# A change to a kernel

A Trainium2 kernel in raw Bass. Each change is traced through the code before it is run; then its result is given, and at the end why.

## The inputs

From the reference program:

~~~python
D_MODEL = 1024
BATCH = 1
SEQ = 1024
DEPTH = 1
DEC_BATCH = 8
DEC_SEQ = 8
PAST_LEN = 4096
PAGE_SIZE = 128
A_HEADS = 6
A_HEAD_DIM = 64
A_WIDTH = A_HEADS * A_HEAD_DIM
DECAY_LORA = 64
ICLR_LORA = 64
GATE_LORA = 128
A_COLS = 3 * A_WIDTH + DECAY_LORA + ICLR_LORA + GATE_LORA
B_HEADS = 6
B_NOPE_DIM = 64
B_ROPE_DIM = 32
B_V_DIM = 64
B_WIDTH = B_HEADS * B_V_DIM
KV_RANK = 256
ROPE_BASE = 10000.0
B_COLS = B_HEADS * (B_NOPE_DIM + B_ROPE_DIM) + KV_RANK + B_ROPE_DIM
Q_BLOCK = 128
C_GROUPS = 4
C_GROUP_DIM = 64
C_WIDTH = C_GROUPS * C_GROUP_DIM
POOL_WINDOWS = (2, 4, 8, 16)
POOL_PREFIX = 15
IN_COLS = A_COLS + B_COLS + C_WIDTH
D_FF = 2816
CONV_WIDTH = 3
NORM_EPS = 1e-6
GN_EPS = A_HEAD_DIM * 1e-5
kernel_name = 'hymba_rwkv7_mla_pool_convglu_step'
~~~

The reference program's inputs, by name, type and shape:

~~~text
x_prompt: float32 [1, 1024, 1024]
x_sample: float32 [8, 8, 1024]
cache_kv_latent: float32 [1, 320, 128, 256]
cache_k_rope: float32 [1, 320, 128, 32]
page_table: int32 [8, 32]
state_wkv: float32 [1, 8, 6, 64, 64]
state_shift: float32 [1, 8, 1408]
state_pool: float32 [1, 8, 15, 256]
state_conv: float32 [1, 8, 2, 2816]
norm_mix_g: float32 [1, 1024]
w_in: float32 [1, 1024, 2528]
mu_shift: float32 [1, 1408]
decay_w0: float32 [1, 384]
decay_w2: float32 [1, 64, 384]
iclr_a0: float32 [1, 384]
iclr_a2: float32 [1, 64, 384]
gate_g2: float32 [1, 128, 384]
k_k: float32 [1, 384]
k_a: float32 [1, 384]
r_k: float32 [1, 6, 64]
lnx_w: float32 [1, 384]
lnx_b: float32 [1, 384]
kv_norm_g: float32 [1, 256]
w_uk: float32 [1, 256, 6, 64]
w_uv: float32 [1, 256, 6, 64]
pool_w: float32 [1, 4, 64, 64]
pool_scale: float32 [1, 256]
w_out: float32 [1, 1024, 1024]
norm_ffn_g: float32 [1, 1024]
w_up: float32 [1, 1024, 5632]
conv_w: float32 [1, 3, 2816]
conv_b: float32 [1, 2816]
w_down: float32 [1, 2816, 1024]
norm_final_g: float32 [1024]
~~~

## The kernel

This version passes the check below. Parts that the changes do not touch are left out, as marked.

~~~python
from contextlib import ExitStack
import numpy as np
import concourse.bass as bass
from concourse import mybir
ALU = mybir.AluOpType
ACT = mybir.ActivationFunctionType
AX_X = mybir.AxisListType.X
AX_XY = mybir.AxisListType.XY
F32 = mybir.dt.float32
F32R = mybir.dt.float32r
I32 = mybir.dt.int32
P = 128
D = 1024
KD = D // P
SEQ = 1024
NB = 8
TS = 8
NS = NB * TS
T = SEQ + NS
TT = (T + P - 1) // P
TPAD = TT * P
# ... lines 22 to 25 left out
HD = 64
AW = H * HD
A_COLS = 3 * AW + 256
A_TILES = A_COLS // P
RANK = 256
ROPE = 32
# ... lines 32 to 37 left out
SCALE = float(HD + ROPE) ** -0.5
# ... lines 39 to 41 left out
NEG = -1e30
# ... lines 43 to 76 left out
        same, near = u // chunk == v // chunk, u // block == v // block
# ... lines 78 to 102 left out
    newmask = np.where(new, 0.0, NEG).astype(f).reshape(P, NB // 2 * NS)
# ... lines 104 to 109 left out
def build(nc, I, outs, upto="all"):
# ... lines 111 to 113 left out
    with ctx:
        def sb(name, words, dt=F32, parts=P):
            return ctx.enter_context(nc.sbuf_tensor(name, [parts, words], dt))
        stage_sems = []
        def sem(name):
            stage_sems.append(nc.alloc_semaphore(name))
            return stage_sems[-1]
# ... lines 121 to 131 left out
        banks8 = ctx.enter_context(nc.psum_tensor("bank", [P, 8 * 512], F32))
        PS = [banks8[:, 512 * i:512 * (i + 1)] for i in range(8)]
# ... lines 134 to 139 left out
        RK_ = RM + 1632
        WORK = 15296
# ... lines 142 to 152 left out
        work = lay("work", RK_, WORK)
# ... lines 154 to 168 left out
        ident, ones = C("ident"), C("ones")
        at = [0]
# ... lines 171 to 184 left out
        ckv_new = piece(RANK + ROPE)[0:NS, :]
        new_t = piece(RANK + ROPE)[0:NS, :]
# ... lines 187 to 200 left out
            def take(self, n):
                self.at += n
                assert self.at <= WORK, self.at
                return work[:, self.at - n:self.at]
# ... lines 205 to 210 left out
        cw = Carve()
# ... lines 212 to 386 left out
        cw = Carve()
        ckv = cw.take(2 * T).rearrange("p (k t) -> p k t", k=2)
        rp = cw.take(2 * T).rearrange("p (k t) -> p k t", k=2)
# ... lines 390 to 553 left out
        cw = Carve(mla_end)
# ... lines 555 to 572 left out
        spare = actA[:, 0:3 * T]
# ... lines 574 to 581 left out
        with nc.Block() as block:
            @block.sync
            def _(sp):
# ... lines 585 to 599 left out
                for i in range(0, TT - 1, 4):
                    sp.wait_ge(n_cp, i + 4)
                    rows = slice(i * P, (i + 4) * P)
# ... lines 603 to 610 left out
            def _(act):
                nc.scalar.activation(sqc, ckv, ACT.Square).then_inc(c_sq, 1)
                for c, (t0, n) in enumerate(CH):
                    act.wait_ge(c_sum, c + 1)
                    nc.scalar.activation(rinv[:, t0:t0 + n], PS[c][:, 0:n], ACT.Sqrt, bias=epsc[:, 0:1],
                                         scale=1.0 / RANK).then_inc(c_rt, 1)
                act.wait_ge(po_t, 4)
                for q, n in enumerate((30, 120, 120, 99)):
                    dst = po_nat[0:n, q] if q < 3 else sh_nat[0:n, :]
                    nc.scalar.copy(dst, PS[6][0:n, q * P:q * P + P]).then_inc(po_cp, 1)
                for m in range(2):
                    for c, (t0, n) in enumerate(CH):
                        act.wait_ge(pool_mm, 3 * m + c + 1)
                        nc.scalar.activation(mixT[:, 6 + m, t0:t0 + n], PS[(3, 0)[m] + c][:, 0:n], ACT.Copy,
                                             scale=vec("pool_scale", m)).then_inc(pool_cp, 1)
                for i in range(8):
                    act.wait_ge(v_mm, i + 1)
                    nc.scalar.copy(vnat[:, i], PS[i % 2][:, 0:AW]).then_inc(v_cp, 1)
            @block.gpsimd
            def _(pool):
                nc.gpsimd.memset(pool_w, 0.0).then_inc(s_pw0, 1)
                pool.wait_ge(s_cs, 16)
                for j, (a, c) in enumerate(rope_jobs):
# ... lines 634 to 640 left out
                    nc.gpsimd.tensor_tensor(rp[0:m, a, t0:t0 + n], rp[0:m, a, t0:t0 + n], rot_sin[0:m, t0:t0 + n],
                                            ALU.add).then_inc(r_done, 1)
            @block.vector
            def _(dve):
                dve.wait_ge(s_cs, 16)
                for c, (t0, n) in enumerate(CH):
                    dve.wait_ge(c_rt, c + 1)
                    dve.reciprocal(rinv[:, t0:t0 + n], rinv[:, t0:t0 + n]).then_inc(c_ri, 1)
# ... lines 649 to 661 left out
                for i in range(TT):
# ... lines 663 to 665 left out
                    if i == TT - 1:
                        dve.tensor_copy(ckv_new, PS[6 + i % 2][0:n, 0:RANK + ROPE]).then_inc(n_cp, 1)
            @block.tensor
            def _(pe):
# ... lines 670 to 674 left out
                for q, src in enumerate((po_p, po_s[:, 0:120], po_s[:, 120:240], shift_out)):
# ... lines 676 to 678 left out
                    pe.transpose(PS[6][0:n, q * P:q * P + P], src, ident).then_inc(po_t, 1)
# ... lines 680 to 719 left out
                for i in range(TT):
# ... lines 721 to 723 left out
                        pe.wait_ge(n_cp, i - 1)
                    for k in range(2):
                        pe.transpose(PS[6 + i % 2][0:n, k * P:(k + 1) * P], ckv[:, k, i * P:i * P + n], ident)
                    pe.transpose(PS[6 + i % 2][0:n, 256:288], rp[64:96, 1, i * P:i * P + n],
                                 ident[64:96, 64:96]).then_inc(n_t, 1)
        if upto == "latent":
# ... lines 730 to 744 stand in the diff
        kv_rows = I["cache_kv_latent"][0].rearrange("n (p r) c -> (n p) (r c)", r=4)
        kr_rows = I["cache_k_rope"][0].rearrange("n (p r) c -> (n p) (r c)", r=8)
        s_pg, s_nm, s_ra = (nc.alloc_semaphore("page_table_in"), nc.alloc_semaphore("tables_in"),
                            nc.alloc_semaphore("row_numbers_set"))
        s_k = [[nc.alloc_semaphore(f"rows_in{f}{i}") for i in range(NL)] for f in range(2)]
        s_kr2 = [nc.alloc_semaphore(f"rope_rows_in{i}") for i in range(NL)]
        def step_of(j):
            return j // NG * NPT + j % NG // 2
        def gather_latents(pool, j, f):
            x, g = loads[j]
            b = x + NX * f
            pool.indirect_dma_start(kslot[2 * (j % NL) + f], None, kv_rows,
                                    bass.IndirectOffsetOnAxis(row_at[:, b, g:g + 1], 0)).then_inc(s_k[f][j % NL], 16)
        def gather_ropes(pool, j):
            x, g = loads[j]
            pool.indirect_dma_start(krr[j % NL], None, kr_rows,
                                    bass.IndirectOffsetOnAxis(rope_at[:, x, g:g + 1], 0)).then_inc(s_kr2[j % NL], 16)
        new_stage()
        cw = Carve(mla_end + 8 * AW)
        qcat = [cw.take(SEQ) for _ in range(4)]
        stat_a = cw.take(4 * 48).rearrange("p (a i) -> p a i", a=4)
        diag = [cw.take(P) for _ in range(2)]
        rope_part = [d[:, 0:NX * NG].bitcast(I32).rearrange("p (x g) -> p x g", x=NX) for d in diag]
        s_rb = nc.alloc_semaphore("rope_rows_by_half")
        kcat = [spare[:, j * SEQ:(j + 1) * SEQ] for j in range(3)] + [kslot[4]]
        prob = [wring[:, j * SEQ:(j + 1) * SEQ] for j in range(2)] + [kslot[5]]
        probT = [wring[:, (4 + j) * 512:(5 + j) * 512] for j in range(4)]
        pairs = [(m, i) for m in range(3) for i in range(8)]
        NQ = len(pairs)
# ... lines 774 to 805 left out
        def copy_weights(eng_copy, eng, u, f):
# ... lines 807 to 811 left out
            eng_copy(probT[2 * (u % 2) + f][:, 0:n], PS[4 + f][:, 0:n]).then_inc(p_cp[f], 1)
# ... lines 813 to 815 left out
        def rope_keys(eng, pair):
            eng.memset(qcat[2 * pair + 1][0:ROPE, :], 0.0)
            eng.memset(kcat[2 * pair + 1][0:ROPE, :], 0.0)
            for f in range(2):
                o = (64, 32)[f]
                ins = eng.tensor_copy(kcat[2 * pair + f][o:o + ROPE, :], rp[64:96, 1, 0:SEQ])
            ins.then_inc(s_kr[pair], 1)
        with nc.Block() as block:
            @block.sync
            def _(sp):
                sp.dma_start(key_heads, I["c_heads"][:, :, 0:32]).then_inc(s_kh, 16)
                sp.dma_start(pages, I["page_table"].rearrange("b n -> (b n)").partition_broadcast(P)).then_inc(s_pg, 16)
                for m in range(3):
                    if m >= 2:
                        sp.wait_ge(sc_mm, 16 * (m - 1))
                    for f in range(2):
                        h = 2 * m + f
                        dst = qcat[2 * (m % 2) + f]
                        r = HD * f
                        sp.dma_start(dst[r:r + HD, :], qn[r:r + HD, m, 0:SEQ]).then_inc(s_q[m % 2], 16)
                        r = ROPE * (h % 4)
                        o = (64, 32)[f]
                        sp.dma_start(dst[o:o + ROPE, :], rp[r:r + ROPE, h // 4, 0:SEQ]).then_inc(s_q[m % 2], 16)
                    if m == 1:
                        rows_are_out(sp)
                        sp.dma_start(newmask, I["c_newmask"].rearrange("q (x c) -> q x c", x=NX)).then_inc(s_nm, 16)
            @block.gpsimd
            def _(pool):
# ... lines 844 to 846 left out
                for r in range(4):
                    rows = slice(32 * r, 32 * r + 32)
# ... lines 849 to 873 left out
            def _(pe):
                def take(use):
                    for kind, x in freed_by[use]:
                        if kind == "keys":
                            pe.wait_ge(keys_cp, 4 * (x + 1))
                        else:
                            pe.wait_ge(p_exp, x + 1)
# ... lines 881 to 952 left out
            def _(dve):
                def softmax_max(it):
                    (m, i), f = pairs[it // 2], it % 2
                    w = (i + 1) * P
                    bank = [PS[b] for b in banks_of["item", it]]
                    dve.wait_ge(sc_mm, it + 1)
                    own = bank[-1][:, (i % 4) * P:(i % 4) * P + P]
                    dve.tensor_tensor(own, own, C("causal"), ALU.add).then_inc(sc_masked, 1)
                    n_max = sum(1 + pairs[j // 2][1] // 4 for j in range(it))
                    if w > 512:
                        dve.tensor_reduce(stat_a[:, 0, it:it + 1], bank[0][:, :], AX_X, ALU.max).then_inc(sc_max, 1)
# ... lines 964 to 968 left out
                    if a:
                        ins = dve.tensor_scalar(stat_a[:, 0, it:it + 1], stat_a[:, 0, it:it + 1],
                                                stat_a[:, 1, it:it + 1], -SCALE, ALU.max, ALU.mult)
                    else:
                        ins = dve.tensor_scalar(stat_a[:, 0, it:it + 1], stat_a[:, 0, it:it + 1], -SCALE, None,
                                                ALU.mult)
                    ins.then_inc(sc_bias, 1)
                def recips(q):
# ... lines 977 to 979 left out
                    if pairs[q][1] >= 4:
                        dve.tensor_tensor(stat_a[:, 1, two], stat_a[:, 1, two], src, ALU.add).then_inc(p_sum, 1)
                        dve.wait_ge(p_sum, sum(1 for _, i in pairs[:q + 1] if i >= 4))
                        src = stat_a[:, 1, two]
                    dve.reciprocal(stat_a[:, 3, two], src).then_inc(p_rec, 2)
# ... lines 985 to 1009 left out
            def _(act):
                def copy_keys(m):
                    for half, b in enumerate(banks_of["keys", m]):
                        act.wait_ge(keys_mm, 2 * m + half + 1)
                        for f in range(2):
                            rows = slice(HD * f, HD * f + HD)
                            nc.scalar.copy(kcat[2 * (m % 2) + f][rows, 512 * half:512 * half + 512],
                                           PS[b][rows, :]).then_inc(keys_cp, 1)
                def weights(it):
# ... lines 1019 to 1023 left out
                    for j, b in enumerate(banks_of["item", it]):
                        n = min(512, w - 512 * j)
                        ins = nc.scalar.activation(prob[it % 3][:, 512 * j:512 * j + n], PS[b][:, 0:n], ACT.Exp,
                                                   bias=stat_a[:, 0, it:it + 1], scale=SCALE,
                                                   accum_out=stat_a[:, 2 - j, it:it + 1])
                    ins.then_inc(p_exp, 1)
# ... lines 1030 to 1032 left out
                for q in range(NQ):
# ... lines 1034 to 1037 left out
                    for n, u in enumerate(units_of[q]):
                        copy_weights(nc.scalar.copy, act, u, 1)
# ... lines 1040 to 1043 left out
        new_stage()
        QN = NX * P
        KB = RANK // 32 + 1
        cw = Carve(WORK - KB * QN)
        q_blk = cw.take(KB * QN).rearrange("p (b x f c) -> p b x f c", b=KB, x=NX, f=2)
        w_uk_b = wring[:, 0:3 * 4 * RANK].rearrange("p (m b q c) -> p m b q c", m=3, b=KB - 1, q=4)
        o_t = spare[:, 0:2 * QN].rearrange("p (k q) -> p k q", k=2)
        s_q0, wu_t, wu_cp, ql_mm, s_nt = (
            sem("queries_cleared"), sem("w_uk_turned"), [sem(f"w_uk_blocks_copied{m}") for m in range(3)], sem("q_lat_ready"),
            sem("new_keys_turned"))
        def by_half(ap, h):
            return ap.rearrange("p (x f c) -> p f x c", x=NX, f=2)[:, :, :, h * TS:(h + 1) * TS]
        def of_sample(ap):
            return ap.rearrange("p (f x t) -> p f x t", f=2, x=NX)
        with nc.Block() as block:
            def pool_scaled(dst, src, by):
                return nc.gpsimd.tensor_scalar(dst, src, by, None, ALU.mult)
            def dve_scaled(dst, src, by):
                return nc.vector.tensor_scalar(dst, src, by, None, ALU.mult)
            def rope_queries(eng_copy, groups):
                for h in range(H):
                    r0 = ROPE * (h % 4)
                    for g in groups:
                        dst = q_blk[ROPE * g:ROPE * (g + 1), KB - 1, :, :, h * TS:(h + 1) * TS]
                        eng_copy(dst.rearrange("p x f c -> p f x c"), of_sample(rp[r0:r0 + ROPE, h // 4, SEQ:T]), SCALE)
            def latent_queries(eng_copy, h):
                src = PS[h].rearrange("p (b f x t) -> p b f x t", b=KB - 1, f=2, x=NX)
                for f in range(2):
                    eng_copy(q_blk[:, 0:KB - 1, :, f, h * TS:(h + 1) * TS], src[:, :, f], SCALE)
            def spread_w(eng_copy, m):
                src = PS[7 - m][:, 0:RANK].rearrange("p (b c) -> p b c", b=KB - 1)
# ... lines 1075 to 1080 stand in the diff
            @block.tensor
            def _(pe):
                for m in range(3):
                    for k in range(2):
                        pe.transpose(PS[7 - m][:, k * P:(k + 1) * P],
                                     w_uk[:, k, m * P:(m + 1) * P], ident).then_inc(wu_t, 1)
                for m in range(3):
                    pe.wait_ge(wu_cp[m], 1)
                    for b in range(KB - 1):
                        for f in range(2):
                            r = slice(HD * f, HD * f + HD)
                            last = pe.matmul(PS[2 * m + f][:, b * NS:(b + 1) * NS],
# ... lines 1093 to 1096 left out
            def _(dve):
# ... lines 1098 to 1100 left out
                dve.transpose(new_t, ckv_new).then_inc(s_nt, 1)
# ... lines 1102 to 1105 left out
            def _(act):
                act.wait_ge(wu_t, 4)
                spread_w(nc.scalar.copy, 1).then_inc(wu_cp[1], 1)
                rope_queries(nc.scalar.mul, (0, 1))
# ... lines 1110 to 1112 left out
        if upto == "queries":
            return
        new_stage()
        cw = Carve()
        KT = 4 * RANK + P
        NK = 3
        key_t = cw.take(NK * 2 * KT).rearrange("p (s c) -> p s c", s=NK)
# ... lines 1120 to 1129 stand in the diff
        LAST = NPT - 1
        (k_t, ds_mm, ds_mask, ds_max, ds_run, dp_exp, dp_fade, dp_t, dp_cp, do_mm, d_acc, d_sum) = (
# ... lines 1132 to 1144 stand in the diff
        s_w2, s_hd = nc.alloc_semaphore("lora_in"), nc.alloc_semaphore("head_sums_in")
        p_kk, pss_mm, p_rn0, p_rt, p_rr = (
            sem("keys_squared"), sem("key_norms_summed"), sem("key_norms_clamped"), sem("key_norms_root"),
            sem("key_norms_inverse"))
        ring_free = 3 + (len(loads) - 1 - 3) // NL * NL
        def loads_of(s):
            x, g = steps[s]
# ... lines 1152 to 1168 stand in the diff
                sp.dma_start(w_uv2, I["w_uv"][0].rearrange("(k p) h d -> p k (h d)", p=P)).then_inc(s_uv, 16)
                sp.wait_ge(do_mm, load_done(ring_free))
                sp.dma_start(w2[0:64], I["decay_w2"][0]).then_inc(s_w2, 16)
                sp.dma_start(w2[64:128], I["iclr_a2"][0]).then_inc(s_w2, 16)
                sp.dma_start(heads_in, I["c_heads"]).then_inc(s_hd, 16)
# ... lines 1174 to 1180 stand in the diff
                        pool.wait_ge(k_t, j - NL + 1)
                    gather_ropes(pool, j)
                    if j >= NL:
                        pool.wait_ge(do_mm, load_done(j - NL))
                    for f in range(2):
                        gather_latents(pool, j, f)
            @block.tensor
            def _(pe):
                def rope_scores(x, both):
                    for q in range(4):
                        rows = slice(32 * q, 32 * q + 32)
                        for f in range(2):
                            for n in range(2):
                                keys = both[rows, n, ROPE_T:].rearrange("p (t f c) -> p f t c", t=8, f=2)[:, f]
                                out = PS[q][HD * f:HD * f + HD, n * P:(n + 1) * P]
                                last = pe.matmul(out.rearrange("p (r c u) -> p u r c", r=4, u=2),
# ... lines 1197 to 1267 stand in the diff
                    for c in range(3):
                        last = pe.matmul(PS[7][32 * c:32 * c + 32, 0:384], key_heads[:, m],
# ... lines 1270 to 1276 stand in the diff
                    if g == 1 and x >= 1:
                        pe.wait_ge(dp_cp, s)
                        turn_joined(x - 1)
                    if s >= 1:
# ... lines 1281 to 1286 stand in the diff
                pe.wait_ge(j_cp, NX)
                pe.wait_ge(s_uv, 16)
                for h in range(H):
                    r = HD * (h % 2)
                    for k in range(2):
                        rhs = by_half(o_t[:, k], h)
                        last = pe.matmul(of_sample(PS[h % 2][r:r + HD, (h // 2) * NS:(h // 2 + 1) * NS]),
# ... lines 1294 to 1296 left out
            def _(dve):
                def turn_keys(j):
                    if j >= NK:
                        dve.wait_ge(ds_mm, step_of(j - NK) + 1)
                    for f in range(2):
                        at_ = f * 4 * RANK
                        dve.wait_ge(s_k[f][j % NL], 16 * (j // NL + 1))
# ... lines 1304 to 1353 stand in the diff
                                  ALU.mult)
                k_a = vecs[:, VEC["k_a"][0]:VEC["k_a"][0] + 3]
# ... lines 1356 to 1367 stand in the diff
                        add_part(s - 1)
                    if s == 1:
                        dve.wait_ge(p_rt, 1)
                        dve.reciprocal(norms[0:96], norms[0:96]).then_inc(p_rr, 1)
                add_part(NSTEP - 1)
                dve.wait_ge(y_mm, 1)
                for h in range(H):
                    r = HD * (h % 2)
                    dve.tensor_copy(mixT[r:r + HD, 3 + h // 2, SEQ:T],
# ... lines 1377 to 1405 stand in the diff
                        ins = nc.scalar.copy(o_t[:, k, x * P:(x + 1) * P], PS[5][:, k * P:(k + 1) * P])
                    ins.then_inc(j_cp, 1)
                for m in range(3):
                    nc.scalar.activation(key_sq[m], sT[:, 3 + m], ACT.Square, scale=vec("k_k", m)).then_inc(p_kk, 1)
# ... lines 1410 to 1415 stand in the diff
                        copy_joined(x - 1)
                    exps(s)
                    copy_weights(s)
                copy_joined(NX - 1)
        if upto == "decode":
            return
        new_stage()
        cw = Carve()
        AR = cw.take(3 * TT * 2 * P).rearrange("p (m i w t) -> p m i w t", m=3, i=TT, w=2)
        loop_base = cw.at
        fresh, lg = (cw.take(TPAD) for _ in range(2))
        assert cw.at <= NORMS
        cw = Carve(NORMS + 384)
        cum, dec, icl, kkn = (cw.take(TPAD) for _ in range(4))
        k2 = res[:, 6 * TPAD:7 * TPAD]
        prod, di = wring[:, 1248:1248 + TPAD], wring[:, 1248 + TPAD:1248 + 2 * TPAD]
# ... lines 1432 to 1444 left out
        with nc.Block() as block:
# ... lines 1446 to 1449 left out
            def _(act):
                def lora(m, w, dst):
                    for c, (t0, n) in enumerate(tch):
                        act.wait_ge(z_mm, 6 * m + 3 * w + c + 1)
                        nc.scalar.activation(dst[:, t0:t0 + n], PS[3 * w + c][:, 0:n], ACT.Tanh, scale=0.5,
                                             bias=halves[:, 3 * w + m:3 * w + m + 1]).then_inc(p_tw, 1)
                def decay_gates(m):
# ... lines 1457 to 1461 left out
                    nc.scalar.activation(x, x, ACT.Identity, bias=ones[:, 0:1]).then_inc(p_t1, 1)
                def key_gates(m):
# ... lines 1464 to 1467 left out
                    nc.scalar.activation(k2s[m % 2], icls[m % 2], ACT.Identity, scale=halves[:, 6 + m:7 + m],
                                         bias=halves[:, 9 + m:10 + m]).then_inc(p_k2, 1)
                def decays(m):
# ... lines 1471 to 1474 left out
                    nc.scalar.activation(decs[m % 2], cums[m % 2], ACT.Exp, scale=DECAY / 2).then_inc(p_ex, 1)
                    nc.scalar.activation(dis[m % 2], cums[m % 2], ACT.Exp, scale=-DECAY / 2).then_inc(p_ex, 1)
# ... lines 1477 to 1489 left out
            def _(pe):
                def gates(m, w):
                    rows = slice(64 * w, 64 * w + 64)
# ... lines 1493 to 1500 left out
                for m in range(3):
                    for c, (t0, n) in enumerate(tch):
# ... lines 1503 to 1505 left out
                        rows = slice(32 * c, 32 * c + 32)
# ... lines 1507 to 1604 left out
        cw = Carve(loop_base)
# ... lines 1606 to 1647 left out
        for i, what, _ in all_ops:
# ... lines 1649 to 2077 left out
        cw = Carve(loop_base)
# ... lines 2079 to 2219 left out
        cw = Carve(KD * T)
# ... lines 2221 to 2244 left out
        LAST = len(stream)
# ... lines 2246 to 2258 left out
        cw = Carve(2 * G * T)
# ... lines 2260 to 2702 left out
~~~

## The check

Each version is built for the chip and then run in the instruction-level simulator with its race detector on. The run must end, and the outputs must be finite and agree with the reference within bounds. A version can fail by a data race, a semaphore race, a deadlock, NaN or inf, wrong values, a read of memory that it has not written, or a refusal by the build. The simulator fills memory that was never written with NaN and refuses most reads of bytes that still belong to an earlier tile.

## Change 1, to the kernel above

~~~diff
--- before.py
+++ after.py
@@ -730,15 +730,15 @@
             return
         NX = NB // 2
         NG = NPAGE // 4
-        NPT = NG // 2 + 1
+        NPT = NG // 2
         NL = 6
         EARLY = 2
         loads = [(x, g) for x in range(NX) for g in range(NG)]
         kslot = [res[:, i * 1024:(i + 1) * 1024] for i in range(6)]
         kslot += [wring[:, i * 1024:(i + 1) * 1024] for i in range(4)]
-        kslot += [work[:, 7680 + i * 1024:7680 + (i + 1) * 1024] for i in range(2)]
+        kslot += [work[:, 7936 + i * 1024:7936 + (i + 1) * 1024] for i in range(2)]
         krr = [res[:, 6144 + i * 2 * P:6144 + (i + 1) * 2 * P] for i in range(5)]
-        krr += [work[:, 9728:9728 + 2 * P]]
+        krr += [work[:, 9984:9984 + 2 * P]]
         pages = res[:, 7424:7680].bitcast(I32)
         row_at = spare[:, 3200:3264].bitcast(I32).rearrange("p (b g) -> p b g", b=NB)
         newmask = res[:, 7680:7936].rearrange("p (x c) -> p x c", x=NX)
@@ -1075,6 +1075,9 @@
                 return eng_copy(w_uk_b[:, m], src.unsqueeze(2).broadcast_to([P, KB - 1, 4, 32]))
             @block.gpsimd
             def _(pool):
+                for f in range(2):
+                    gather_latents(pool, EARLY, f)
+                gather_ropes(pool, EARLY)
                 nc.gpsimd.memset(q_blk[:, :, :, :, H * TS:HD], 0.0).then_inc(s_q0, 1)
                 pool.wait_ge(s_q0, 1)
                 rope_queries(pool_scaled, (2, 3))
@@ -1120,10 +1123,14 @@
         ROPE_T = 2 * 4 * RANK
         pr = spare[:, 2 * QN:2 * QN + 1024]
         prT = spare[:, 2 * QN + 1024:2 * QN + 2048]
-        o_nat = cw.take(2 * RANK).rearrange("p (s c) -> p s c", s=2)
-        neg_mx, run, sums, fade, total = (cw.take(NX * NPT).rearrange("p (x g) -> p x g", x=NX) for _ in range(5))
-        tot = cw.take(NX)
-        assert cw.at <= 7680 and 9728 + 2 * P <= WORK - KB * QN, cw.at
+        o_nat = cw.take(NX * RANK).rearrange("p (x c) -> p x c", x=NX)
+        state_at = 2 * QN + 2048
+        neg_mx, run, sums, fade, total = (
+            spare[:, state_at + i * NX * (NPT + 1):state_at + (i + 1) * NX * (NPT + 1)].rearrange("p (x g) -> p x g", x=NX)
+            for i in range(5))
+        tot = spare[:, state_at + 5 * NX * (NPT + 1):state_at + 5 * NX * (NPT + 1) + NX]
+        assert state_at + 5 * NX * (NPT + 1) + NX <= 3200
+        assert cw.at <= 7936 and 9984 + 2 * P <= WORK - KB * QN, cw.at
         w_uv2 = res[:, 7936:8704].rearrange("p (k c) -> p k c", k=2)
         steps = [(x, g) for x in range(NX) for g in range(NPT)]
         NSTEP = len(steps)
@@ -1132,13 +1139,16 @@
             sem("keys_turned"), sem("dscores_ready"), sem("dscores_masked"), sem("dscores_max"),
             sem("running_max"), sem("dweights_ready"), sem("fades_ready"), sem("dweights_turned"),
             sem("dweightsT_copied"), sem("dparts_ready"), sem("dparts_added"), sem("weight_sums_added"))
+        h_mm, h_mask, h_run, h_exp, h_t, h_cp, h_o, h_acc = (
+            sem("new_scores_ready"), sem("new_scores_masked"), sem("new_scores_max"), sem("new_weights_ready"),
+            sem("new_weights_turned"), sem("new_weightsT_copied"), sem("new_parts_ready"), sem("new_parts_written"))
         s_uv = sem("w_uv_in")
         j_rec, j_t, j_cp, j_ready = sem("sums_recip"), sem("joined_turned"), sem("joined_copied"), sem("joined")
         y_mm = sem("decode_values_ready")
-        NORMS = 9728 + 2 * P
+        NORMS = 9984 + 2 * P
         norms = work[:, NORMS:NORMS + 384]
         assert NORMS + 384 <= WORK - KB * QN
-        key_sq = [spare[:, 0:TPAD], spare[:, TPAD:2 * TPAD], work[:, 7680:7680 + TPAD]]
+        key_sq = [spare[:, 0:TPAD], spare[:, TPAD:2 * TPAD], work[:, 7936:7936 + TPAD]]
         w2 = wring[:, 0:AW]
         g2 = wring[:, AW:2 * AW]
         heads_in = wring[:, 768:1248].rearrange("p (m c) -> p m c", m=3)
@@ -1152,17 +1162,13 @@
             j = x * NG + 2 * g
             return sorted((j, j + 1), key=lambda i: i % NK)
         def parts_done(s):
-            x, g = steps[s]
-            return x * (NG + 1) + (2 * g + 2 if g < LAST else NG + 1)
+            return 2 * s + 2
         def load_done(j):
-            return j // NG * (NG + 1) + j % NG + 1
-        def fades(s):
-            x, g = steps[s]
-            return x * LAST + g
+            return j + 1
         def scores_of(s):
-            n, w = (4, 2 * P) if steps[s][1] < LAST else (2, 32)
-            by_bank = banks8[:, 0:n * 512].rearrange("p (q w) -> p q w", q=n)
-            return by_bank[:, :, 0:w]
+            return banks8[:, 0:4 * 512].rearrange("p (q w) -> p q w", q=4)[:, :, 0:2 * P]
+        new_scores = banks8[:, 4 * 512:6 * 512].rearrange("p (q w) -> p q w", q=2)[:, :, 0:NX * 32]
+        new_scores = new_scores.rearrange("p q (x c) -> p x q c", x=NX)
         with nc.Block() as block:
             @block.sync
             def _(sp):
@@ -1174,7 +1180,7 @@
                 sp.dma_start(g2, I["gate_g2"][0]).then_inc(s_w2, 16)
             @block.gpsimd
             def _(pool):
-                for j in range(EARLY, len(loads)):
+                for j in range(EARLY + 1, len(loads)):
                     if j == NL - 1:
                         pool.wait_ge(pss_mm, 1)
                     if j >= NL:
@@ -1197,71 +1203,78 @@
                                                  q_blk[rows, KB - 1, x, f, :], keys, start=False, stop=True,
                                                  skip_group_check=True)
                     return last
+                def new_token_scores():
+                    for x in range(NX):
+                        for b in range(KB):
+                            for q in range(2):
+                                rows = slice(32 * q, 32 * q + 32)
+                                for f in range(2):
+                                    last = pe.matmul(PS[4 + q][HD * f:HD * f + HD, 32 * x:32 * x + 32],
+                                                     q_blk[rows, b, x, f, :], new_t[rows, 32 * b:32 * b + 32],
+                                                     start=(b == 0), stop=(b == KB - 1), skip_group_check=True)
+                    last.then_inc(h_mm, 1)
+                def turn_new_weights():
+                    pe.wait_ge(h_exp, NX)
+                    pe.wait_ge(p_rn0, 1)
+                    for x in range(NX):
+                        last = pe.transpose(PS[6][0:NS, x * P:(x + 1) * P], pr[:, x * NS:(x + 1) * NS], ident)
+                    last.then_inc(h_t, 1)
+                def new_token_values():
+                    pe.wait_ge(h_cp, 1)
+                    for x in range(NX):
+                        pe.matmul(PS[7 - x // 2][:, x % 2 * RANK:(x % 2 + 1) * RANK], prT[0:NS, x * P:(x + 1) * P],
+                                  ckv_new[:, 0:RANK], start=True, stop=True).then_inc(h_o, 1)
                 def dscores(s):
                     x, g = steps[s]
                     if s >= 1:
                         pe.wait_ge(dp_exp, s)
-                    if g < LAST:
-                        a, b_ = (j % NK for j in loads_of(s))
-                        pe.wait_ge(k_t, max(loads_of(s)) + 1)
-                        both = key_t[:, a:b_ + 1:b_ - a]
-                    for b in range(KB):
-                        if g < LAST and b == KB - 1:
-                            last = rope_scores(x, both)
-                            break
-                        for q in range(4 if g < LAST else 2):
+                    a, b_ = (j % NK for j in loads_of(s))
+                    pe.wait_ge(k_t, max(loads_of(s)) + 1)
+                    both = key_t[:, a:b_ + 1:b_ - a]
+                    for b in range(KB - 1):
+                        for q in range(4):
                             rows = slice(32 * q, 32 * q + 32)
                             for f in range(2):
                                 out = PS[q][HD * f:HD * f + HD, 0:2 * P]
-                                if g < LAST:
-                                    keys = both[rows, :, f * 4 * RANK:(f + 1) * 4 * RANK].rearrange("p j (r c) -> p j r c", r=4)
-                                    keys = keys[:, :, :, 32 * b:32 * b + 32]
-                                    out = out.rearrange("p (j r c) -> p j r c", j=2, r=4)
-                                else:
-                                    keys, out = new_t[rows, 32 * b:32 * b + 32], out[:, 0:32]
-                                last = pe.matmul(out, q_blk[rows, b, x, f, :], keys, start=(b == 0),
-                                                 stop=(b == KB - 1), skip_group_check=True)
-                    last.then_inc(ds_mm, 1)
+                                keys = both[rows, :, f * 4 * RANK:(f + 1) * 4 * RANK]
+                                keys = keys.rearrange("p j (r c) -> p j r c", r=4)[:, :, :, 32 * b:32 * b + 32]
+                                pe.matmul(out.rearrange("p (j r c) -> p j r c", j=2, r=4), q_blk[rows, b, x, f, :],
+                                          keys, start=(b == 0), stop=False, skip_group_check=True)
+                    rope_scores(x, both).then_inc(ds_mm, 1)
                 def turn_weights(s):
                     pe.wait_ge(dp_exp, s + 1)
                     if s >= 1:
                         pe.wait_ge(dp_cp, s)
-                    if steps[s][1] < LAST:
-                        for r in range(8):
-                            last = pe.transpose(PS[4 + r // 4][:, (r % 4) * P:(r % 4 + 1) * P],
-                                                pr[:, r * P:(r + 1) * P], ident)
-                    else:
-                        last = pe.transpose(PS[4][0:NS, 0:P], pr[:, 0:NS], ident)
+                    for r in range(8):
+                        last = pe.transpose(PS[4 + r // 4][:, (r % 4) * P:(r % 4 + 1) * P],
+                                            pr[:, r * P:(r + 1) * P], ident)
                     last.then_inc(dp_t, 1)
                 def dvalues(s):
                     x, g = steps[s]
                     bank = PS[6 + s % 2]
                     pe.wait_ge(dp_cp, s + 1)
-                    if s == 1:
-                        pe.wait_ge(p_rn0, 1)
+                    if s == 0:
+                        pe.wait_ge(h_acc, 2)
                     if s >= 2:
                         pe.wait_ge(d_acc, s - 1)
-                    if g < LAST:
-                        for n in range(2):
-                            j = x * NG + 2 * g + n
-                            at_ = loads_of(s).index(j) * 512
-                            for r in range(4):
-                                for f in range(2):
-                                    rows = kslot[2 * (j % NL) + f]
-                                    col = at_ + r * P + HD * f
-                                    last = pe.matmul(bank[HD * f:HD * f + HD, 0:RANK], prT[:, col:col + HD],
-                                                     rows[:, r * RANK:(r + 1) * RANK], start=(n == 0 and r == 0),
-                                                     stop=(n == 1 and r == 3), skip_group_check=True)
-                            last.then_inc(do_mm, 1)
-                    else:
-                        pe.matmul(bank[:, 0:RANK], prT[0:NS, 0:P], ckv_new[:, 0:RANK], start=True,
-                                  stop=True).then_inc(do_mm, 1)
+                    for n in range(2):
+                        j = x * NG + 2 * g + n
+                        at_ = loads_of(s).index(j) * 512
+                        for r in range(4):
+                            for f in range(2):
+                                rows = kslot[2 * (j % NL) + f]
+                                col = at_ + r * P + HD * f
+                                last = pe.matmul(bank[HD * f:HD * f + HD, 0:RANK], prT[:, col:col + HD],
+                                                 rows[:, r * RANK:(r + 1) * RANK], start=(n == 0 and r == 0),
+                                                 stop=(n == 1 and r == 3), skip_group_check=True)
+                        last.then_inc(do_mm, 1)
                 def turn_joined(x):
                     pe.wait_ge(j_ready, x + 1)
                     for k in range(2):
                         last = pe.transpose(PS[5][:, k * P:(k + 1) * P],
-                                            o_nat[:, x % 2, k * P:(k + 1) * P], ident)
+                                            o_nat[:, x, k * P:(k + 1) * P], ident)
                     last.then_inc(j_t, 1)
+                new_token_scores()
                 pe.wait_ge(s_kh, 16)
                 for m in range(3):
                     pe.wait_ge(p_kk, m + 1)
@@ -1270,7 +1283,6 @@
                                          key_sq[m][:, 384 * c:384 * c + 384], start=(m == 0), stop=(m == 2),
                                          skip_group_check=True)
                 last.then_inc(pss_mm, 1)
-                pe.wait_ge(s_nm, 16)
                 for s in range(NSTEP):
                     x, g = steps[s]
                     dscores(s)
@@ -1281,6 +1293,9 @@
                         dvalues(s - 1)
                     if g == 1 and x >= 1:
                         pe.wait_ge(j_cp, x)
+                    if s == 0:
+                        turn_new_weights()
+                        new_token_values()
                     turn_weights(s)
                 dvalues(NSTEP - 1)
                 turn_joined(NX - 1)
@@ -1304,50 +1319,54 @@
                         dve.transpose(key_t[:, j % NK, at_:at_ + 4 * RANK], kslot[2 * (j % NL) + f])
                     dve.wait_ge(s_kr2[j % NL], 16 * (j // NL + 1))
                     dve.transpose(key_t[:, j % NK, ROPE_T:], krr[j % NL]).then_inc(k_t, 1)
+                def new_tokens_max():
+                    dve.wait_ge(h_mm, 1)
+                    dve.tensor_tensor(new_scores, new_scores, newmask.rearrange("p x (q c) -> p x q c", q=2), ALU.add
+                                      ).then_inc(h_mask, 1)
+                    dve.wait_ge(h_mask, 1)
+                    dve.tensor_reduce(run[:, :, 0], new_scores, AX_XY, ALU.max, negate=True).then_inc(h_run, 1)
+                def new_token_parts():
+                    dve.wait_ge(h_exp, NX)
+                    dve.tensor_copy(total[:, :, 0], sums[:, :, 0]).then_inc(d_sum, 1)
+                    for i in range(2):
+                        dve.wait_ge(h_o, 2 * i + 2)
+                        dve.tensor_copy(o_nat[:, 2 * i:2 * i + 2].rearrange("p x c -> p (x c)"), PS[7 - i]
+                                        ).then_inc(h_acc, 1)
                 def softmax_max(s):
                     x, g = steps[s]
                     dve.wait_ge(ds_mm, s + 1)
-                    src = scores_of(s)
-                    if g == LAST:
-                        dve.tensor_tensor(src, src, newmask[:, x].rearrange("p (q c) -> p q c", q=2), ALU.add
-                                          ).then_inc(ds_mask, 1)
-                        dve.wait_ge(ds_mask, x + 1)
-                    if g == 0:
-                        dve.tensor_reduce(run[:, x, 0:1], src, AX_XY, ALU.max, negate=True).then_inc(ds_run, 1)
-                        return
-                    dve.tensor_reduce(neg_mx[:, x, g:g + 1], src, AX_XY, ALU.max, negate=True).then_inc(ds_max, 1)
-                    dve.wait_ge(ds_max, fades(s))
-                    dve.wait_ge(ds_run, s)
-                    dve.tensor_tensor(run[:, x, g:g + 1], run[:, x, g - 1:g], neg_mx[:, x, g:g + 1], ALU.min
+                    dve.tensor_reduce(neg_mx[:, x, g + 1:g + 2], scores_of(s), AX_XY, ALU.max, negate=True
+                                      ).then_inc(ds_max, 1)
+                    dve.wait_ge(ds_max, s + 1)
+                    dve.wait_ge(h_run, 1)
+                    if g >= 1:
+                        dve.wait_ge(ds_run, s)
+                    dve.tensor_tensor(run[:, x, g + 1:g + 2], run[:, x, g:g + 1], neg_mx[:, x, g + 1:g + 2], ALU.min
                                       ).then_inc(ds_run, 1)
                 def add_part(s):
                     x, g = steps[s]
-                    o = o_nat[:, x % 2, :]
-                    src = PS[6 + s % 2][:, 0:RANK]
+                    o = o_nat[:, x, :]
+                    w = fade[:, x, g + 1:g + 2]
                     dve.wait_ge(do_mm, parts_done(s))
-                    if g == 0:
-                        if x >= 2:
-                            dve.wait_ge(j_t, x - 1)
-                        dve.tensor_copy(o, src).then_inc(d_acc, 1)
-                        dve.tensor_copy(total[:, x, 0:1], sums[:, x, 0:1]).then_inc(d_sum, 1)
-                        return
-                    w = fade[:, x, g:g + 1]
-                    dve.wait_ge(dp_fade, fades(s))
-                    dve.wait_ge(d_acc, s)
-                    dve.scalar_tensor_tensor(out=o, in0=o, scalar=w, in1=src, op0=ALU.mult, op1=ALU.add
-                                             ).then_inc(d_acc, 1)
-                    dve.wait_ge(d_sum, s)
-                    dve.scalar_tensor_tensor(out=total[:, x, g:g + 1], in0=total[:, x, g - 1:g], scalar=w,
-                                             in1=sums[:, x, g:g + 1], op0=ALU.mult, op1=ALU.add).then_inc(d_sum, 1)
+                    dve.wait_ge(dp_fade, s + 1)
+                    dve.wait_ge(h_acc, 2)
+                    if g >= 1:
+                        dve.wait_ge(d_acc, s)
+                    dve.scalar_tensor_tensor(out=o, in0=o, scalar=w, in1=PS[6 + s % 2][:, 0:RANK], op0=ALU.mult,
+                                             op1=ALU.add).then_inc(d_acc, 1)
+                    dve.wait_ge(d_sum, s + 1)
+                    dve.scalar_tensor_tensor(out=total[:, x, g + 1:g + 2], in0=total[:, x, g:g + 1], scalar=w,
+                                             in1=sums[:, x, g + 1:g + 2], op0=ALU.mult, op1=ALU.add).then_inc(d_sum, 1)
                     if g == LAST:
-                        dve.wait_ge(d_sum, s + 1)
-                        dve.reciprocal(tot[:, x:x + 1], total[:, x, g:g + 1]).then_inc(j_rec, 1)
+                        dve.wait_ge(d_sum, s + 2)
+                        dve.reciprocal(tot[:, x:x + 1], total[:, x, g + 1:g + 2]).then_inc(j_rec, 1)
                         dve.wait_ge(d_acc, s + 1)
                         dve.wait_ge(j_rec, x + 1)
                         dve.tensor_scalar(o, o, tot[:, x:x + 1], None, ALU.mult).then_inc(j_ready, 1)
                 dve.wait_ge(s_nm, 16)
                 for j in range(2):
                     turn_keys(j)
+                new_tokens_max()
                 dve.wait_ge(pss_mm, 1)
                 dve.tensor_scalar(norms[0:96], PS[7][0:96, 0:384], 1e-24, None, ALU.max).then_inc(p_rn0, 1)
                 dve.tensor_scalar(halves[:, 0:6], vecs[:, VEC["decay_w0"][0]:VEC["decay_w0"][0] + 6], 0.5, None,
@@ -1356,12 +1375,12 @@
                 dve.tensor_scalar(halves[:, 6:9], k_a, 0.5, None, ALU.mult)
                 dve.tensor_scalar(halves[:, 9:12], k_a, -0.5, 1.0, ALU.mult, ALU.add)
                 for s in range(NSTEP):
-                    x, g = steps[s]
-                    following = [j for j in range(x * NG + 2 * g + 2, x * NG + 2 * g + 4)
-                                 if g < LAST and j < len(loads)]
+                    following = [j for j in range(2 * s + 2, 2 * s + 4) if j < len(loads)]
                     for j in following[:1]:
                         turn_keys(j)
                     softmax_max(s)
+                    if s == 0:
+                        new_token_parts()
                     for j in following[1:]:
                         turn_keys(j)
                     if s >= 1:
@@ -1377,29 +1396,32 @@
                                     PS[h % 2][r:r + HD, (h // 2) * NS:(h // 2 + 1) * NS])
             @block.scalar
             def _(act):
+                def new_token_exps():
+                    act.wait_ge(h_run, 1)
+                    for x in range(NX):
+                        nc.scalar.activation(pr[:, x * NS:(x + 1) * NS].rearrange("p (q c) -> p q c", q=2),
+                                             new_scores[:, x], ACT.Exp, bias=run[:, x, 0:1],
+                                             accum_out=sums[:, x, 0:1]).then_inc(h_exp, 1)
+                    act.wait_ge(h_t, 1)
+                    nc.scalar.copy(prT[0:NS, 0:NX * P], PS[6][0:NS]).then_inc(h_cp, 1)
                 def exps(s):
                     x, g = steps[s]
                     act.wait_ge(ds_run, s + 1)
                     if s >= 1:
                         act.wait_ge(dp_t, s)
-                    if g < LAST:
-                        dst = pr.rearrange("p (j q c) -> p q j c", q=4, c=32)
-                        src = scores_of(s).rearrange("p q (j c) -> p q j c", c=32)
-                    else:
-                        dst, src = pr[:, 0:NS].rearrange("p (q c) -> p q c", q=2), scores_of(s)
-                    nc.scalar.activation(dst, src, ACT.Exp, bias=run[:, x, g:g + 1],
-                                         accum_out=sums[:, x, g:g + 1]).then_inc(dp_exp, 1)
-                    if g >= 1:
-                        nc.scalar.activation(fade[:, x, g:g + 1], run[:, x, g - 1:g], ACT.Exp, bias=run[:, x, g:g + 1],
-                                             scale=-1.0).then_inc(dp_fade, 1)
+                    dst = pr.rearrange("p (j q c) -> p q j c", q=4, c=32)
+                    src = scores_of(s).rearrange("p q (j c) -> p q j c", c=32)
+                    nc.scalar.activation(dst, src, ACT.Exp, bias=run[:, x, g + 1:g + 2],
+                                         accum_out=sums[:, x, g + 1:g + 2]).then_inc(dp_exp, 1)
+                    nc.scalar.activation(fade[:, x, g + 1:g + 2], run[:, x, g:g + 1], ACT.Exp,
+                                         bias=run[:, x, g + 1:g + 2], scale=-1.0).then_inc(dp_fade, 1)
                 def copy_weights(s):
                     act.wait_ge(dp_t, s + 1)
+                    if s == 0:
+                        act.wait_ge(h_o, NX)
                     if s >= 1:
                         act.wait_ge(do_mm, parts_done(s - 1))
-                    if steps[s][1] < LAST:
-                        nc.scalar.copy(prT, banks8[:, 4 * 512:6 * 512]).then_inc(dp_cp, 1)
-                    else:
-                        nc.scalar.copy(prT[0:NS, 0:P], PS[4][0:NS, 0:P]).then_inc(dp_cp, 1)
+                    nc.scalar.copy(prT, banks8[:, 4 * 512:6 * 512]).then_inc(dp_cp, 1)
                 def copy_joined(x):
                     act.wait_ge(j_t, x + 1)
                     for k in range(2):
@@ -1410,6 +1432,7 @@
                 act.wait_ge(p_rn0, 1)
                 nc.scalar.activation(norms[0:96], norms[0:96], ACT.Sqrt).then_inc(p_rt, 1)
                 nc.scalar.activation(sT[0:64, 9], sT[0:64, 9], ACT.Tanh)
+                new_token_exps()
                 for s in range(NSTEP):
                     x, g = steps[s]
                     if g == 1 and x >= 1:
~~~

### Trace

1. Hunks in order.
- Constants: NPT 5 to 4; `kslot[10:12]` and `krr[5]` move 256 words up in `work`.
- Queries stage: pool gathers load 2 before its memset.
- Layout: `o_nat` gets four slots; `neg_mx, run, sums, fade, total, tot` move to `spare`.
- New semaphores `h_*`; NORMS and `key_sq[2]` move.
- `parts_done`, `load_done` simplified; `new_scores` is a view of banks 4 and 5.
- Pool loop starts at 3.
- PE: new-token scores (banks 4, 5), transposes (bank 6) and values (banks 7, 6); the last-step branches and the `s_nm` wait go.
- DVE: `new_tokens_max`, `new_token_parts`, rewritten running max and sums.
- ACT: `new_token_exps`, rewritten `exps` and `copy_weights`.

2. Space. NG = 32/4 = 8, NX = 4, 16 steps, 32 loads. KT = 1152, so `key_t` takes 3·2304 = 6912 words and `o_nat` 1024: `cw.at` = 7936, which meets the assert exactly. Slots 10 and 11 fill 7936..9984, `krr[5]` 9984..10240, norms 10240..10624. q_blk starts at 15296 − 9·512 = 10688. The following stage has AR 6912 + 2304 = 9216 ≤ NORMS, then 10624 + 4·1152 = 15232 ≤ 15296. It fits by 64 words (256 bytes) as far as printed; lines 1432 to 1444 are left out.

3. State in `spare`. `state_at` = 1024 + 2048 = 3072; five arrays of 20 plus 4 end at 3176. `prT` ends at 3072 and `row_at` begins at 3200, so no printed view overlaps. Where `rope_at` and `key_heads` lie is left out; they stay unsettled. Column 0 of `neg_mx` and `fade` is never written; is it read? Reads use `g + 1`, so no.

4. Early gather of load 2. It writes `kslot[4]`, `kslot[5]` and `krr[2]`, that is res 4096..6144 and 6656..6912. `kcat[3]` and `prob[2]` used the first two in the attention block, which has ended. The queries block's printed lines touch `w_uk_b` in wring, q_blk in work and PSUM, not those res words. The home of `w_uk` is left out, but it could not share slots 4 and 5 if attention reads it too. Its semaphores come from `nc.alloc_semaphore`, not `sem`, as for loads 0 and 1, which also cross stages. The decode loop starts at 3, so load 2 is counted once, and `16 * (j // NL + 1)` = 16 fits.

5. Accumulation groups of `new_token_scores`. x is outermost, then b, q, f. Could `start` for x = 1 erase x = 0? As the Trainium skill's PSUM page says, `first_mm` clears the bits of the bank in the written quadrants, not the data. All nine b of x = 0 precede x = 1, so its sums are final. Row tile q goes to bank 4 + q, so two row tiles never meet in one bank. `new_t`, `ckv_new` and q_blk come from earlier blocks. The removed `s_nm` wait on PE protects no printed PE read; DVE, which reads newmask, keeps `dve.wait_ge(s_nm, 16)`.

6. Mask and max. `new_scores` is [P, 4, 2, 32] with steps 32, 512, 1; newmask becomes the same shape. One input is PSUM, the other SBUF, which is legal, with three free dims. The max over XY gives [P, 4] into `run[:, :, 0]`. `h_mask` separates the two DVE instructions, and `h_run` releases ACT. A fully masked row, if there were one, would get run 1e30, exp 1 and later fade exp(−1e30 − …) = 0: finite.

7. `pr` against `key_sq`. `pr[:, 0:256]` is spare 1024..1280, inside `key_sq[0]` and `key_sq[1]`. Can ACT overwrite squares the PE still reads? ACT first passes `act.wait_ge(p_rn0, 1)`; DVE raises that after `pss_mm`, on the last norm matmul. Closed.

8. First step on PE. Norm sums go to bank 7, then `dscores(0)` to banks 0–3 after `k_t` 2. `turn_new_weights` waits `h_exp` 4 and `p_rn0` 1 and fills bank 6 with four [64, 128] transposes, 512 columns. ACT waits `h_t`, copies to `prT[0:64, 0:512]`, raises `h_cp`. Only then do the value matmuls write bank 7 (x = 0, 1) and bank 6 (x = 2, 3). Bank 7 was read by DVE before `p_rn0`; bank 6 by ACT before `h_cp`.

9. Release of those banks. DVE waits `h_o` 2 and reads bank 7 while PE may write bank 6: different banks. Then `h_o` 4 and bank 6. `dvalues(0)`, writing bank 6, waits `h_acc` 2; `dvalues(1)` follows on the same queue. `turn_weights(0)` writes banks 4 and 5 only after `h_exp` 4 and `dp_exp` 1. `exps(0)` overwrites `pr` after ACT passed `h_t`; `copy_weights(0)` overwrites `prT` after `h_o` 4. No reader is left behind.

10. Does the start deadlock? DVE: keys 0 and 1, `h_mm` (PE's first work), `pss_mm`, key 2 (gathered early), `ds_mm` 1, then `h_exp` and `h_o`. ACT needs `h_run`, `h_t`, then `ds_run` 1, which `softmax_max(0)` gives before `new_token_parts`. PE needs `h_exp` and `h_cp` from ACT, neither of which waits for parts. It advances.

11. Counts. `do_mm` rises once per load, so `load_done(j)` = j + 1 and `parts_done(s)` = 2s + 2; at s = 15 this is 32. `d_sum` starts with the copy (1): `add_part(s)` waits s + 1, the reciprocal s + 2. `d_acc` has no initial increment: s − 1 in `dvalues(s)` means part s − 2 was read from the same bank. `ds_max`, `ds_run`, `dp_fade` rise once per step. At g = 0 the base is column 0 and `h_acc` 2 is waited.

12. Middle trip, x = 1, s = 5. `turn_joined(0)` waits `dp_cp` 5 and `j_ready` 1; the latter comes from `add_part(3)` in DVE's trip 4, fed by `dvalues(3)` in PE's trip 4. ACT copies bank 5, `j_cp` 1 frees it before `turn_weights(5)`. The dropped `j_t` wait goes with a reused slot that no longer exists, as `o_nat` is indexed by x.

13. Ring. Gather 6 waits `k_t` 1 and `do_mm` 1, from `dvalues(0)` in PE's trip 1; DVE needs key 6 in trip 2. Gather 31 waits `do_mm` 26, from `dvalues(12)`. Slot 10 and `krr[5]` at load 5 wait `pss_mm`, which covers moved `key_sq[2]`. `ring_free` = 27, the last load on slots 6 and 7; `do_mm` 28 releases wring. The final `turn_joined(3)` follows `dvalues(15)`, which waits `dp_cp` 16.

14. Weighing. No race, deadlock or wrong index appears in the printed lines. The riskiest new access is writing `pr` and `prT` for the new tokens beside `key_sq` and before step 0; `act.wait_ge(p_rn0, 1)`, `act.wait_ge(h_t, 1)` and `act.wait_ge(h_o, NX)` close it. What remains open is hidden placement in `spare` 3072..3176 and res 6656..6912, and the stage with 64 words of slack. The forecast is a pass.

Verdict before the run: it passes the check (chance of passing: 77 in 100).

### Result

The version failed with a data race.

~~~text
RaceCondition: Serialization hazard (Pool instruction with Q7 core 2 reading SBUF partitions 32-47 then Pool instruction with Q7 core 0 reading SBUF partitions 32-47): the earlier instruction completes at semaphore $146 >= 16 and engine Pool has only waited for $146 >= 0 when the current instruction issues; two Q7 cores both reading, or both writing, the same 16 SBUF partitions at the same time can corrupt data and hang the Pool engine (seen on trn2 hardware). Make the Pool engine wait for the earlier instruction's completion before it issues the current one.
Earlier instruction:
I-4994 :  PL DMACopy out=[dt.float32@residualT_49_set+4096:[[8704, 128], [1, 1024]]] in=[dt.float32@in_cache_kv_latent_dram_set:[[1024, 10240], [1, 1024]], dt.int32@mixedT_50_set+3202:[[8704, 128], [1, 1]], R[Pool_last_index_4992]] queue=qPoolDynamic mode=Copy oob_is_err=True cce_op=AluOpType.bypass single_packet=False ant_dge_precooked=False  update:S[rows_in02]+=16
Current instruction:
I-5005 :  PL TensorScalarPtr out=[dt.float32@work_55_set+993736:[[15296, 32], [64, 2], [128, 4], [1, 8]]] in=[dt.float32@work_55_set+492672:[[15296, 32], [1, 64]], 0.10206207261596575] op0=AluOpType.mult reverse0=False op1=AluOpType.bypass reverse1=False apply_transpose=False is_tensor_scalar_addr=False is_scalar_tensor_tensor=False is_tensor_tensor_scan=False negate_second_output=False 
~~~

## Trying a fix

I-4994 is `gather_latents(pool, EARLY, f)` with f = 0: its output is `kslot[4]`, its offsets are column 3202 of `row_at` on 128 partitions, and it raises `rows_in02`. Q7 core 2 reads partitions 32-47 of those offsets. I-5005 reads `work` at 492672 = 32 * 15296 + 3200, so it starts at partition 32: `rope_queries` with h = 1, r0 = 32. Cores count from that start, so core 0 reads 32-47. Between them Pool waits only for `s_q0`, which the memset raises. The change's early gathers in front of `rope_queries` set this off. The f = 1 gather and, likely, `gather_ropes` stand alike. Pool needs all three completions before `rope_queries`; gathering afterwards instead would need a completion wait on the scaled copies, which carry no increment.

~~~diff
--- before.py
+++ after.py
@@ -1081,4 +1081,7 @@
                 nc.gpsimd.memset(q_blk[:, :, :, :, H * TS:HD], 0.0).then_inc(s_q0, 1)
                 pool.wait_ge(s_q0, 1)
+                for f in range(2):
+                    pool.wait_ge(s_k[f][EARLY], 16)
+                pool.wait_ge(s_kr2[EARLY], 16)
                 rope_queries(pool_scaled, (2, 3))
             @block.tensor
~~~

All three gathers of load 2 are complete before any scaled copy reads `rp`, so no Q7 core still reads their offsets. The counts fit: each semaphore gets its first 16 from load 2, and load 8 raises it again only after these waits on Pool. The gathers wait for nothing later, so no deadlock arises, and no space is added. The remaining risk is a second fault in the decode block, which the run had not reached, or in hidden placement. Chance of passing: 82 in 100.

The patched version passed the check.

The run confirms the cure: with the three waits Pool reads `rp` only after load 2 has landed. It does not show which of the three waits are needed, and nothing was run on a chip. The early gather stays but loses its overlap with Pool's rope queries.

"column 3202 of `row_at`" is wrong: word 3202 is column 2 of `row_at`, which starts at 3200. "before any scaled copy reads `rp`" holds for Pool alone; `rope_queries(nc.scalar.mul, (0, 1))` on ACT does not wait for these gathers.

## Why change 1 failed

The rule, stated by the message, concerns partitions and not bytes: two Q7 cores must not both read, or both write, the same 16 at once, and Pool's issue order does not keep them apart. Before the change, load 2 was gathered in the next block, so in this block no gather stood ahead of the rope queries. A chip can be harmed too: the hazard is real on trn2.

The trace in hindsight. Step 4 went wrong. It cleared the early gather by bytes alone: "The queries block's printed lines touch `w_uk_b` in wring, q_blk in work and PSUM, not those res words" is a list of addresses, and it leaves out `rp`, which the rope queries read and which is one side of the hazard. It never set the gather beside the Pool instructions behind it, nor asked which core reads which partitions through `row_at` and `rp[r0:r0 + ROPE, ...]`. Step 14's "No race" rests on that omission.

The printed code held the evidence. `r0 = ROPE * (h % 4)` starts operands at 32, 64 and 96 as well as 0, while the index operand `row_at[:, b, g:g + 1]` starts at 0. The memset covers columns `H * TS:HD` and the rope queries columns below `H * TS`: disjoint bytes, yet `pool.wait_ge(s_q0, 1)` stands between them. It separates instructions whose start partitions differ, and it does not cover a gather. The patched version adds waits that do.

The space in step 2 and the ring counts in step 13 hold.

To carry over. When a Pool instruction, a gather included, is moved in front of other Pool instructions, list the start partition of every operand on both sides, a gather's index column included; if two Q7 cores would both read, or both write, the same 16 partitions, look for a Pool wait that covers the earlier instruction's completion, even where no byte is shared.
